# A change to a kernel

A Trainium2 kernel in raw Bass. Each change is traced through the code before it is run; then its result is given, and at the end why.

## The inputs

From the reference program:

~~~python
D_MODEL = 1024
BATCH = 1
SEQ = 1024
DEPTH = 1
MIX_WIDTH = D_MODEL
RWKV_WIDTH = MIX_WIDTH // 2
RWKV_HEAD_DIM = 64
RWKV_HEADS = RWKV_WIDTH // RWKV_HEAD_DIM
RWKV_DECAY_LORA = 64
RWKV_AAA_LORA = 64
RWKV_GATE_LORA = 128
RWKV_GN_EPS = 64e-5
GLA_WIDTH = MIX_WIDTH - RWKV_WIDTH
GLA_HEADS = 4
GLA_DV = GLA_WIDTH // GLA_HEADS
GLA_DK = GLA_DV // 2
GLA_KEY_WIDTH = GLA_HEADS * GLA_DK
GLA_GATE_LORA = 16
GLA_GATE_TEMP = 16.0
GLA_CHUNK = 64
CONV_WIDTH = 3
PLE_DIM = 256
D_FF = -(-8 * D_MODEL // (3 * 256)) * 256
NORM_EPS = 1e-6
RWKV_SPLITS = (RWKV_WIDTH, 2 * RWKV_WIDTH, 3 * RWKV_WIDTH,
               3 * RWKV_WIDTH + 2 * RWKV_DECAY_LORA,
               3 * RWKV_WIDTH + 2 * RWKV_DECAY_LORA + RWKV_AAA_LORA)
RWKV_IN_WIDTH = RWKV_SPLITS[-1] + RWKV_GATE_LORA
GLA_SPLITS = (2 * GLA_KEY_WIDTH + GLA_WIDTH, 2 * GLA_KEY_WIDTH + 2 * GLA_WIDTH)
GLA_IN_WIDTH = GLA_SPLITS[-1] + 2 * GLA_GATE_LORA
IN_WIDTH = RWKV_IN_WIDTH + GLA_IN_WIDTH
GRID_W = 64
def setup_inputs(seed=0):
    out = dict(first_inputs(seed))
    for name, value in second_inputs(seed + 1).items():
        if name != "x":
            out[name + "_2"] = value
    return out
def setup_inputs(seed=0):
    import zlib
    import numpy as np
    out = dict(_drawn_inputs(seed))
    spreads = {}
    factors = {'rwkv_ln_b': 5.857,
     'gla_a_up': 3.0,
     'ple_gate_b': 8.0,
     'ctx_2': 6.264,
     'c_ctx_2': 3.003,
     'b_ada_2': 3.407,
     'norm1_g_2': 8.0,
     'norm2_g_2': 22.074,
     'dw_bias_2': 36.919,
     'conv_ln_g_2': 51.803,
     'conv_ln_b_2': 47.371,
     'rpb_2': 25.1,
     'final_g_2': 21.769}
    for name, (base, spread) in spreads.items():
        noise = np.random.default_rng([zlib.crc32(name.encode()), seed]).standard_normal(out[name].shape)
        drawn = base * np.exp(spread * noise) if base else spread * noise
        out[name] = __import__('jax').numpy.asarray(drawn.astype(out[name].dtype))
    for name, factor in factors.items():
        out[name] = (out[name] * factor).astype(out[name].dtype)
    return out
~~~

## The kernel

This version passes the check below. Parts that the changes do not touch are left out, as marked.

~~~python
import math
from contextlib import ExitStack
import numpy as np
import concourse.bass as bass
from concourse import mybir
F32 = mybir.dt.float32
F32R = mybir.dt.float32r
ALU = mybir.AluOpType
ACTF = mybir.ActivationFunctionType
AX = mybir.AxisListType
PART = 128
TOK = 1024
HALF = 512
D = 1024
DC = D // PART
CH = 64
NBLK = TOK // PART
RW = 512
RPAIR = 4
LANES = 2 * RPAIR
# ... lines 21 to 27 stand in the diff
CTX = 256
HEADS = 8
GRID = 64
ROWS = TOK // GRID
WIN_R, WIN_C = 8, 16
RPB_R, RPB_C = 2 * WIN_R - 1, 2 * WIN_C - 1
# ... lines 34 to 37 left out
def constants():
    c = {}
    f = np.float32
    c["ident"] = np.eye(PART, dtype=f)
    t = np.arange(PART)
    same = (t[:, None] // CH) == (t[None, :] // CH)
    tri = np.zeros((2, PART, 2, PART), f)
    s, q = t[:, None], t[None, :]
    for d, (inc, exc) in enumerate((((s <= q), (s < q)), ((s >= q), (s > q)))):
# ... lines 47 to 66 stand in the diff
    m[:, 1, 0] = tt[:, None] > tt[None, :]
# ... lines 68 to 85 stand in the diff
    c["head_ones"] = hb.astype(f)
    c["head_sel"] = np.stack([t < CH, t >= CH], 1).astype(f)
    n = 16
    inv = (np.float32(10000.0) ** (-np.arange(n, dtype=f) / n)).astype(f)
    tok = np.arange(TOK)
    ch = np.arange(64)
    p = np.where((ch < 32)[:, None], (tok // GRID)[None, :], (tok % GRID)[None, :]).astype(f)
    ang = (p * inv[ch % n][:, None]).astype(f)
    sign = np.where((ch % 32) < 16, -1.0, 1.0).astype(f)[:, None]
    c["rope_cos"] = np.tile(np.cos(ang), (2, 1)).astype(f)
    c["rope_sin"] = np.tile(np.sin(ang) * sign, (2, 1)).astype(f)
    c["swap"] = (s == (q ^ 16)).astype(f)
    cs = np.clip(np.arange(GRID) - WIN_C // 2, 0, GRID - WIN_C)
    inside = (np.arange(GRID)[None, :] >= cs[:, None]) & (np.arange(GRID)[None, :] < cs[:, None] + WIN_C)
    c["col_mask"] = np.tile(np.where(inside, 0.0, NEG).astype(f), (2, 1))
    return c
class Count:
    real = False
    def __init__(self, nc, name, step):
        self.sem, self.step, self.n, self.at = nc.alloc_semaphore(name), step, 0, {}
    def one(self, *name):
        self.n += 1
        if name:
            self.at[name] = self.n
        return self.sem, self.step
# ... lines 111 to 123 left out
    def wait_ge(self, *marks):
        for counter, n in marks:
            if counter.real and n > self.seen.get(counter, 0):
                self.seen[counter] = n
                self.e.wait_ge(counter.sem, n * counter.step)
# ... lines 129 to 136 left out
def blk(n):
    return slice(n * PART, (n + 1) * PART)
def rep(ap, n):
    return ap.unsqueeze(1).to_broadcast([ap.shape[0], n] + list(ap.shape[1:]))
def rep_mid(ap, n):
    return ap.unsqueeze(2).to_broadcast([ap.shape[0], ap.shape[1], n, ap.shape[2]])
def rep_last(ap, n):
    return ap.to_broadcast([ap.shape[0], ap.shape[1], n])
H01 = [slice(0, 64), slice(64, 128)]
class Columns:
    def __init__(self):
        self.rows, self.at, self.n = [], {}, 0
    def add(self, name, ap2d):
        self.at[name] = self.n
        r = 0
        while r < ap2d.shape[0]:
            k = min(ap2d.shape[0] - r, PART - self.n % PART)
            self.rows.append((self.n, k, ap2d[r:r + k, :]))
            self.n += k
            r += k
class Kernel:
    def __init__(self, nc, ins, out):
# ... lines 159 to 161 left out
        self.act = self.engine("act", nc.scalar)
        self.dve = self.engine("dve", nc.vector)
        self.pool = self.engine("pool", nc.gpsimd)
        self.sp = self.engine("sp", nc.sync)
        self.engines = (self.pe, self.act, self.dve, self.pool, self.sp)
        self.t_misc, self.t_h, self.t_st, self.t_in = (self.transfer(n) for n in ("t_misc", "t_h", "t_st", "t_in"))
# ... lines 168 to 173 stand in the diff
        self.t_d = [self.transfer(f"t_d{n}") for n in range(2)]
        self.t_out = [self.transfer(f"t_out{n}") for n in range(2)]
        self.ps = nc.alloc_psum_tensor("ps", [PART, 8, HALF], F32)
        self.room, self.made, self.also = 0, 0, {}
        self.dram = {}
        for n, shape in (("h", (NBLK, PART, D)), ("rows", (4, D)), ("la", (NBLK, PART, 512)), ("sg", (2, NBLK + 1, PART, RW)), ("lo", (3, PART, TOK)),
                         ("nd", (2, LANES, PART, CH)), ("zd", (2, 8, 4, 2, 2, 16, 16)), ("v", (PART, 4, TOK)), ("y_gla", (PART, 4, TOK)),
                         ("rpb", (HEADS, RPB_R, GRID, PART))):
            self.dram[n] = nc.dram_tensor(f"{n}_dram", shape, F32, kind="Internal").ap()
# ... lines 183 to 186 left out
    def transfer(self, name):
        t = Count(self.nc, name, 16)
        self.counters.append(t)
        return t
    def sb(self, name, shape, dt=F32):
        n = 4
        for s in shape[1:]:
            n *= s
        self.made += 1
        t = self.nc.alloc_sbuf_tensor_at(f"{name}_{self.made}", shape, dt, offset=self.base + self.room)
        self.room += -(-n // 32) * 32
        assert self.base + self.room <= self.nc.sbuf_usable_end, (name, self.room)
        return t
# ... lines 200 to 204 left out
    def col(self, name, k=0, rows=PART):
        at = self.cols_at[name] + k
# ... lines 207 to 225 left out
        i, sb = self.i, self.sb
# ... lines 227 to 242 left out
        self.columns, self.cols_at, self.nt = c, c.at, -(-c.n // PART)
        self.base = -(-self.nc.sbuf_base // 32) * 32
        self.cols = sb("cols", [PART, self.nt * PART])
        self.ident, self.ones = sb("ident", [PART, PART]), sb("ones", [PART, PART])
# ... lines 247 to 250 left out
        self.rows = sb("rows", [PART, self.nt, PART])
        self.room = self.r0 = r0
        self.plan_block1()
        self.plan_tail()
    def plan_block1(self):
        sb = self.sb
        r0 = self.room
        self.room = self.nc.sbuf_usable_end // 32 * 32 - self.base - 20 * TOK
        self.aw, self.a_x, self.a_c = [sb("aw", [PART, HALF]) for k in range(4)], [sb("a_x", [PART, HALF]) for k in range(2)], [sb("a_c", [PART, HALF]) for k in range(2)]
        self.a_t = [sb("a_t", [PART, HALF]) for k in range(2)]
        self.room = r0
# ... lines 262 to 265 left out
        r2 = self.room
        self.room = r0
        self.B = sb("B1", [PART, DC, TOK])
        self.A = sb("A1", [PART, DC, TOK])
        self.room = r2
        self.g_qkv, self.g_gate = sb("g_qkv", [PART, 8, TOK]), sb("g_gate", [PART, 4, TOK])
        r3 = self.room
# ... lines 273 to 277 left out
        r5 = self.room
        self.g_la = sb("g_la", [PART, NBLK, 512])
        self.room = r3 - 4 * TOK * 4
        self.g_lb = sb("g_lb", [PART, NBLK, 512])
        self.room = r3 - 4 * TOK * 4
        self.x_w = [sb("x_w", [PART, DC, PART]) for k in range(2)]
# ... lines 284 to 296 stand in the diff
        self.room = r3 + 64 * TOK - 4 * TOK
        self.g_tmp = sb("g_tmp", [PART, 2, TOK])
        self.room = r2
        self.rkv = sb("r_rkv", [PART, 12, TOK])
        r4 = self.room
# ... lines 302 to 306 left out
        self.room = r4
# ... lines 308 to 313 left out
        self.room = r4
        self.tri, self.gram_mask = sb("tri", [PART, 2, 2 * PART]), sb("gram_mask", [PART, 2, 2, CH])
        self.lev_mask, self.eye, self.eye16 = sb("lev_mask", [PART, 2, 2, CH]), sb("eye", [PART, CH]), sb("eye16", [32, 2, 16, 16])
# ... lines 317 to 320 left out
        self.XT, self.S = ([sb(n, [PART, LANES, CH]) for k in range(2)] for n in ("s_XT", "s_S"))
        self.T, self.Rn, self.U = (sb(n, [PART, LANES, CH]) for n in ("s_T", "s_Rn", "s_U"))
        self.N16, self.Z16, self.tmp16 = sb("s_N16", [32, 2, 16, 16]), sb("s_Z16", [32, 2, 2, 16, 16]), sb("s_tmp16", [32, 128])
        self.F, self.last = [sb("s_F", [PART, LANES, 1]) for k in range(3)], sb("s_last", [PART, LANES, 1])
        self.room = r0 + 4 * TOK * 4
        self.NM, self.BK = [sb("s_NM", [PART, LANES, 2, CH]) for k in range(3)], sb("s_BK", [PART, LANES, 2, CH])
        self.room = r2 + 8 * TOK * 4
        self.VT = sb("s_VT", [PART, NSUB, 4, CH])
        self.room = r4
# ... lines 330 to 334 left out
        self.room = self.r0 + int(1024 * kb)
        return self.sb(name, shape, dt)
    def plan_tail(self):
        put, wide, rows = self.put, [PART, DC, TOK], [PART, NBLK, D]
        hf, row = [PART, DC, HALF], [PART, D]
        self.o_w, self.o_wh, self.ys = put(32, "o_w", [PART, DC, D]), put(140, "o_wh", [PART, DC, D], F32R), put(172, "ys_h", wide, F32R)
        self.o_wl, self.ys_l = put(32, "o_wl", [PART, DC, D], F32R), put(0, "ys_l", wide, F32R)
        self.H = put(64, "H", rows)
# ... lines 343 to 367 left out
        self.sc, self.P, self.PT = ([put(at + 3 * k, n, [PART, 768]) for k in range(2)] for n, at in (("sc", 0), ("P", 6), ("PT", 184)))
# ... lines 369 to 466 left out
        sp, w = self.sp, blocks[j]
# ... lines 468 to 488 left out
        pe, ps, begun = self.pe, self.ps, set()
# ... lines 490 to 515 left out
    def rsqrt_dve(self, tag, n, sums, op0, c0, op1=None, c1=None, src=None, dst=None):
# ... lines 517 to 547 left out
        sp = self.sp
        sp.e.dma_start(self.ident[:], self.i["k_ident"]).then_inc(*self.t_misc.one("ident"))
        sp.wait_ge(self.dve["zeroed"])
        for at, k, src in self.columns.rows:
# ... lines 552 to 590 left out
    def load_x_dve(self):
        dve, at = self.dve, self.cols_at["norm_mix_pre"]
# ... lines 593 to 607 left out
    def gla_in_sp(self):
        sp, i, blocks = self.sp, self.i, self.gla_blocks()
# ... lines 610 to 616 left out
        for d in range(2):
            sp.e.dma_start(self.g_aup[16 * d:16 * d + 16, 256 * d:256 * d + 256], i["gla_a_up"][0, d]).then_inc(*self.t_misc.one())
            sp.e.dma_start(self.g_ab[:, 256 * d:256 * d + 256], i["gla_a_b"][0, d:d + 1, :].to_broadcast([PART, 256])) \
                .then_inc(*self.t_misc.one("g_ab"))
# ... lines 621 to 627 left out
        sp.e.dma_start(self.dram["rpb"].rearrange("h r q c -> (h r) q c"), rep(self.rp[:], GRID)).then_inc(*self.t_h.one("rpb"))
        for j in range(7, 13):
            self.split_load_sp("g", self.w, blocks, j)
        sp.wait_ge(self.dve["la", 1])
        sp.e.dma_start(self.dram["la"].rearrange("n p c -> p n c"), self.g_la[:]).then_inc(*self.t_misc.one("la"))
        self.meet(sp, "gla_in", self.t_misc["la"], self.t_h["rpb"])
    def gla_in_pe(self):
        pe, blocks = self.pe, self.gla_blocks()
        def decays(t):
            pe.wait_ge(self.dve["alo"], self.t_misc["g_ab"], self.act["x_inv"])
# ... lines 638 to 641 left out
        after = {(j, 1): (lambda t=j - 2: decays(t)) for j in range(2, 6)}
        after[0, 1] = lambda: self.over_pe("x", NBLK, self.x_w[0][:].rearrange("p a b -> p (a b)"))
# ... lines 644 to 649 left out
    def gla_in_act(self):
        act, at, blocks = self.act, self.cols_at, self.gla_blocks()
        act.e.activation(self.cc[:, :, 0], self.cols[:, at["c_2"]:at["c_2"] + DC], ACTF.Silu).then_inc(*act.one())
        act.e.activation(self.cc[:, :, 1], self.cols[:, at["c_ctx"]:at["c_ctx"] + DC], ACTF.Silu).then_inc(*act.one("cc"))
# ... lines 654 to 660 left out
        act.e.activation(two(self.g_inv[:]), self.ps[:, 6:8, :], ACTF.Copy).then_inc(*act.one("x_inv"))
        act.wait_ge(act["cc"])
        hs = (slice(0, NBLK // 2), slice(NBLK // 2, NBLK))
        for j in range(13):
# ... lines 665 to 667 left out
            if 2 <= j < 10:
                act.wait_ge(self.dve["g_cv", j - 1])
                act.e.activation(self.g_qkv[:, j - 2, :], self.g_cv[(j - 1) % 2][:], ACTF.Silu).then_inc(*act.one("g_s", j - 1))
# ... lines 671 to 673 left out
            if j == 4:
                act.c.activation(self.g_qkv[:, 0:2, :], self.g_qkv[:, 0:2, :], ACTF.Copy, scale=CH ** -0.5).then_inc(*act.one())
            if j == 7:
                for n, h in enumerate(hs):
                    act.wait_ge(self.dve["lb", n])
                    act.e.activation(self.g_lb[:, h], self.g_lb[:, h], ACTF.Exp).then_inc(*act.one("lb", n))
# ... lines 680 to 686 left out
    def gla_in_dve(self):
        dve, blocks = self.dve, self.gla_blocks()
        la, lb = self.g_la, self.g_lb
# ... lines 690 to 701 left out
        for j in range(13):
            rows = 32 if j == 0 else PART
# ... lines 704 to 710 left out
            dve.c.tensor_tensor(two(to), self.bank2(j, rows), two(self.g_inv[0:rows]), ALU.mult).then_inc(*dve.one("g_read", j))
# ... lines 712 to 719 left out
            else:
                dve.at["g_cv", j] = dve.n
            for t in (2 * j - 4, 2 * j - 3) if 2 <= j < 6 else ():
                dve.wait_ge(self.pe["g_la", t], self.t_misc["g_ab"])
                dve.c.tensor_tensor(la[:, t], self.ps[:, 6 + t % 2, :], self.g_ab[:], ALU.add).then_inc(*dve.one("la0", t))
                dve.c.scalar_tensor_tensor(out=lb[:, t], in0=la[:, t], scalar=-1.0, in1=la[:, t], op0=ALU.mult, op1=ALU.min) \
                    .then_inc(*dve.one("lb", t // 4))
                dve.c.tensor_scalar(la[:, t], la[:, t], 0.0, None, ALU.min).then_inc(*dve.one())
            if j == 8:
                for n in range(2):
                    h = slice(4 * n, 4 * n + 4)
                    dve.wait_ge(self.act["ln", n])
                    dve.c.tensor_tensor(la[:, h], la[:, h], lb[:, h], ALU.subtract).then_inc(*dve.one("la", n))
            if j in (7, 8, 11):
                self.ada_bias_dve((7, 8, 11).index(j))
# ... lines 735 to 886 stand in the diff
        for h in range(4):
            pe.wait_ge(self.act["go_sq", h])
            self.token_sums_pe(self.g_tmp[:, h % 2, :], self.ones[:, 0:2], 16 * h, NBLK, "go_sums", h)
        for h in range(4):
            if h:
# ... lines 892 to 894 left out
    def gla_out_act(self):
        act = self.act
        for h in range(4):
            if h >= 2:
                act.wait_ge(self.pe["go_sums", h - 2])
            act.e.activation(self.g_tmp[:, h % 2, :], self.g_o[:, h, :], ACTF.Square).then_inc(*act.one("go_sq", h))
# ... lines 901 to 927 left out
    def rwkv_in_sp(self):
        sp, blocks = self.sp, self.rwkv_blocks()
# ... lines 930 to 932 left out
        sp.e.dma_start(self.dram["y_gla"], self.g_o[:]).then_inc(*self.t_keep.one("y_gla"))
# ... lines 934 to 936 left out
        sp.e.dma_start(self.dram["lo"][0], self.r_wlo[:]).then_inc(*self.t_st.one())
        sp.e.dma_start(self.dram["lo"][1, 0:CH], self.r_alo[:]).then_inc(*self.t_st.one())
        sp.e.dma_start(self.dram["lo"][2], self.r_sglo[:]).then_inc(*self.t_st.one("lo"))
# ... lines 940 to 944 left out
        after = {(j, 1): (lambda g=g: self.ada_sum_pe(g)) for g, j in zip(range(4, 11), (3, 5, 6, 8, 10, 11, 13))}
        after[0, 1] = lambda: self.over_pe("xr", NBLK, self.r_sh[1][:])
# ... lines 947 to 949 left out
    def rwkv_in_act(self):
        act, blocks = self.act, self.rwkv_blocks()
        act.wait_ge(self.pe["xr", "over"])
        act.e.activation(two(self.r_inv[:]), self.ps[:, 6:8, :], ACTF.Copy).then_inc(*act.one("xr_inv"))
# ... lines 954 to 967 left out
    def rwkv_in_dve(self):
# ... lines 969 to 974 left out
        for j in range(15):
            dst, mu, rows = self.rwkv_dst(j)
# ... lines 977 to 980 left out
            dve.c.tensor_tensor(two(z[0:rows, 1:TOK + 1]), self.bank2(j, rows), two(self.r_inv[0:rows]), ALU.mult).then_inc(*dve.one("r_read", j))
            dve.c.tensor_tensor(s[0:rows], z[0:rows, 0:TOK], z[0:rows, 2:TOK + 2], ALU.add).then_inc(*dve.one())
# ... lines 983 to 991 left out
    def rwkv_prep_sp(self):
        sp, i, sg = self.sp, self.i, self.dram["sg"]
        sp.e.dma_start(self.dram["v"], self.rkv[:, 8:12, :]).then_inc(*self.t_keep.one("v"))
        sp.wait_ge(self.dve["mod_rows"])
        sp.e.dma_start(self.dram["rows"].rearrange("r (c p) -> c r p", p=PART), self.mod_rows[:].rearrange("c (r p) -> c r p", p=PART)) \
            .then_inc(*self.t_b[0].one("rows"))
        for dst, src in ((self.r_wlo2[:], self.dram["lo"][0]), (self.r_alo2[:], self.dram["lo"][1, 0:CH]), (self.r_hsel[:], i["k_head_sel"]),
                         (self.r_aup[:], i["rwkv_a_up"][0])):
            sp.e.dma_start(dst, src).then_inc(*self.t_misc.one())
        sp.wait_ge(self.dve["wup0"])
        for d in range(2):
            sp.e.dma_start(self.r_wup[CH * d:CH * d + CH, d, :], i["rwkv_w_up"][0, d]).then_inc(*self.t_misc.one())
# ... lines 1004 to 1012 left out
        pe, ps = self.pe, self.ps
# ... lines 1014 to 1080 left out
        sp, i, sg, pe, dve = self.sp, self.i, self.dram["sg"], self.pe, self.dve
# ... lines 1082 to 1110 left out
    def hb(self, d, b, at=0):
# ... lines 1112 to 1130 left out
    def rwkv_scan_pe(self):
        pe, act, dve, ps = self.pe, self.act, self.dve, self.ps
# ... lines 1133 to 1141 left out
        for u in range(-2, NSUB):
            n, m = u + 2, u + 1
            if u >= 0:
                tok = [w[0] // CH for w in self.gla_where(u // 2, u % 2)]
                S, XT, AR, BKT, MM, NM = self.S[u % 2], self.XT[u % 2], self.AR[u % 3], self.BKT[u % 3], self.MM[u % 3], self.NM[u % 3]
# ... lines 1147 to 1222 left out
    def rwkv_scan_act(self):
        pe, act, dve, ps = self.pe, self.act, self.dve, self.ps
        L = [slice(0, 4), slice(4, 8)]
# ... lines 1226 to 1261 left out
    def substitute_dve(self, n):
# ... lines 1263 to 1267 left out
        N, Z = self.N16[:, 0], self.Z16[:, 0, 1]
        def both(x, second, first, rest):
            return bass.AP(tensor=x.tensor, offset=x.offset + first, ap=[x.ap[0], [second - first, 2]] + rest)
        for s in range(15):
# ... lines 1272 to 1274 left out
            rows = both(Z, zn + (q + 1) * 16, p, [[16, k], [1, s + 1]])
# ... lines 1276 to 1280 left out
    def rwkv_scan_dve(self):
        pe, act, dve, ps = self.pe, self.act, self.dve, self.ps
        L = [slice(0, 4), slice(4, 8)]
# ... lines 1284 to 1288 left out
        def products(n):
            t, AR, F = n // 2, self.AR[n % 3], self.F[n % 3]
            where = self.gla_where(t, n % 2)
            for d in range(2):
                tok, s = where[d]
                tc, W = slice(s * CH, (s + 1) * CH), slice(tok, tok + CH)
                last = s * CH + (CH - 1 if d == 0 else 0)
# ... lines 1296 to 1305 left out
                dve.c.tensor_copy(self.last[:, L[d]], self.Ei[:, L[d], last:last + 1]).then_inc(*dve.one("pr", n, d))
        products(0)
        for u in range(-2, NSUB):
# ... lines 1309 to 1315 left out
            if u >= 0:
                S, Sn = self.S[u % 2], self.S[(u + 1) % 2]
                for d in range(2):
                    dve.wait_ge(pe["ss", u, d])
                    dve.e.tensor_tensor(Sn[:, L[d]], S[:, L[d]], self.hb(d, 3), ALU.add).then_inc(*dve.one("S", u, d))
# ... lines 1321 to 1328 left out
            if u >= 0:
                for d in range(2):
                    tok = self.gla_where(u // 2, u % 2)[d][0]
                    yv = self.B[:, 0:4, tok:tok + CH]
# ... lines 1333 to 1351 left out
        sp, i = self.sp, self.i
# ... lines 1353 to 1366 left out
    def low_in_place(self, eng, low, x, high, *name):
        eng.e.tensor_tensor(low, x, high.bitcast(F32), ALU.subtract).then_inc(*eng.one(*name))
# ... lines 1369 to 1434 left out
        pe, act, dve, ps = self.pe, self.act, self.dve, self.ps
# ... lines 1436 to 1470 left out
        act.e.activation(junk, x, ACTF.Square, accum_out=self.st[:, 0, c]).then_inc(*act.one(tag, "sq", t))
# ... lines 1472 to 1509 left out
        sp, i = self.sp, self.i
# ... lines 1511 to 1577 left out
    def mlp_sp(self, tag, f, nblk, ups, down, first, rows=lambda: None):
        sp, pe = self.sp, self.pe
# ... lines 1580 to 1599 left out
    def part_act(self, high, x, *name):
        self.act.e.activation(high, x, ACTF.Copy).then_inc(*self.act.one(*name))
    def part_dve(self, low, x, high, *name):
        self.dve.e.tensor_tensor(low, x, high.bitcast(F32), ALU.subtract).then_inc(*self.dve.one(*name))
    def mlp_pe(self, tag, f, nblk, nb, x, read, turn, ready, between=lambda: None):
        pe, act, dve, ps = self.pe, self.act, self.dve, self.ps
# ... lines 1606 to 1660 left out
        last = downs(nblk - 1)
# ... lines 1662 to 1700 left out
    def mlp_dve(self, tag, f, nblk, finish, hidden, add, early, tail=lambda t: None):
# ... lines 1702 to 1760 left out
        sp, i, pe = self.sp, self.i, self.pe
# ... lines 1762 to 1962 left out
    def ada_gain_dve(self):
        dve, at = self.dve, self.cols_at
        for k, (g, sc, who) in enumerate((("norm1_g_2", 8, 0), ("norm1_g_2", 8, 1), ("norm2_g_2", 32, 0))):
# ... lines 1966 to 1972 left out
        sp, i, pe, act, dve = self.sp, self.i, self.pe, self.act, self.dve
# ... lines 1974 to 2020 left out
        pe, ps, act, dve = self.pe, self.ps, self.act, self.dve
# ... lines 2022 to 2024 left out
        after = {(j, 0): (lambda j=j: self.context_product_pe(j)) for j in range(12, 20)}
        after[0, 0] = lambda: self.hx_turn_pe(NBLK - 2)
        after[1, 0] = lambda: self.hx_turn_pe(NBLK - 1)
        after[1, 1] = self.context_pe
# ... lines 2029 to 2111 left out
        act, pe, dve, ps = self.act, self.pe, self.dve, self.ps
# ... lines 2113 to 2182 left out
        sp = self.sp
# ... lines 2184 to 2186 left out
    def attention_pe(self):
        pe, act, dve, ps = self.pe, self.act, self.dve, self.ps
# ... lines 2189 to 2207 left out
        def values(t, u):
            pr, rs = u % 4, self.windows(t)[u // 4][0]
# ... lines 2210 to 2239 left out
    def attention_act(self):
        pe, act, dve, ps = self.pe, self.act, self.dve, self.ps
# ... lines 2242 to 2262 left out
        def folded(t, n):
            act.wait_ge(pe["fold", t, n])
            tok = (2 * t + n) * GRID
            act.e.activation(self.Ya[:, :, tok:tok + GRID], ps[:, 7, 256 * n:256 * n + 256].rearrange("p (u c) -> p u c", u=4), ACTF.Copy) \
                .then_inc(*act.one("Y", t, n))
        for t in range(NBLK):
            for n in range(2):
                tok = (2 * t + n) * GRID
# ... lines 2271 to 2286 left out
    def attention_dve(self):
        pe, act, dve, ps = self.pe, self.act, self.dve, self.ps
# ... lines 2289 to 2291 left out
        for pr in range(4):
# ... lines 2293 to 2321 left out
        for t in range(NBLK):
            for n in range(2):
                tok = (2 * t + n) * GRID
# ... lines 2325 to 2338 left out
        sp, i = self.sp, self.i
# ... lines 2340 to 2368 left out
        dve, bank = self.dve, self.hn_bank(t)
# ... lines 2370 to 2435 left out
    def mlp2_sp(self):
        w1, w2 = self.i["w_mlp1_2"][0], self.i["w_mlp2_2"][0]
        def rows():
# ... lines 2439 to 2487 left out
        sp, out = self.sp, self.out.rearrange("b (n p) c -> n p (b c)", p=PART)
# ... lines 2489 to 2510 left out
~~~

## The check

Each version is built for the chip and then run in the instruction-level simulator with its race detector on. The run must end, and the outputs must be finite and agree with the reference within bounds. A version can fail by a data race, a semaphore race, a deadlock, NaN or inf, wrong values, a read of memory that it has not written, or a refusal by the build. The simulator fills memory that was never written with NaN and refuses most reads of bytes that still belong to an earlier tile.

## Change 1, to the kernel above

~~~diff
--- before.py
+++ after.py
@@ -21,7 +21,7 @@
 LEVELS = 6
 NSUB = 16
 GPAIR = 2
-GLEV = LEVELS + 1
+GLEV = LEVELS
 GSLOT = GLEV + 2
 DFF = 2816
 DFF2 = 4096
@@ -47,20 +47,22 @@
         tri[d, :, 0] = DECAY * np.where(same, inc.astype(f) - 0.5, 0)
         tri[d, :, 1] = DECAY * np.where(same, exc.astype(f) - 0.5, 0)
     c["tri"] = np.ascontiguousarray(tri.transpose(1, 0, 2, 3)).reshape(PART, -1)
-    g = np.zeros((2, PART, GSLOT, PART), f)
+    tt = np.arange(CH)
+    g, gm = np.zeros((2, CH, GSLOT, CH), f), np.zeros((2, CH, GLEV * CH + 1), f)
     for d in range(2):
-        pos = (t % CH) if d == 0 else (CH - 1 - t % CH)
+        pos = tt if d == 0 else CH - 1 - tt
         ps, pq = pos[:, None], pos[None, :]
-        for lev in range(1, GLEV):
-            w = 2 ** (lev - 1)
+        for lev in range(GLEV):
+            w = 2 ** lev
             mid = (pq // (2 * w)) * 2 * w + w
-            m = np.where(pq >= mid, (ps >= mid) & (ps <= pq), (ps > pq) & (ps < mid))
-            g[d, :, lev] = m & same
-        g[d, :, GLEV] = (ps <= pq) & same
-        g[d, :, GLEV + 1] = (ps > pq) & same
+            g[d, :, lev] = np.where(pq >= mid, (ps >= mid) & (ps <= pq), (ps > pq) & (ps < mid))
+            gm[d, :, lev * CH:(lev + 1) * CH] = (ps // (2 * w) == pq // (2 * w)) & (ps < mid) & ((pq >= mid) | ((ps == pq) & (pq == mid - 1)))
+        g[d, :, GLEV] = ps <= pq
+        g[d, :, GLEV + 1] = ps > pq
+        gm[d, :, GLEV * CH] = pos == CH - 1
     g /= 16.0
-    c["gsum"] = np.ascontiguousarray(g.transpose(1, 0, 2, 3)).reshape(PART, -1)
-    tt = np.arange(CH)
+    c["gsum"] = np.tile(g.transpose(1, 0, 2, 3).reshape(CH, -1), (2, 1))
+    c["gla_mask"] = np.tile(gm.transpose(1, 0, 2).reshape(CH, -1), (2, 1))
     m = np.zeros((CH, 2, 2, CH), f)
     m[:, 0, 0] = tt[:, None] < tt[None, :]
     m[:, 0, 1] = tt[:, None] <= tt[None, :]
@@ -68,18 +70,14 @@
     m[:, 1, 1] = tt[:, None] >= tt[None, :]
     c["gram_mask"] = np.tile(m.reshape(CH, -1), (2, 1))
     lm = np.zeros((CH, LEVELS, 2, CH), f)
-    gm = np.zeros((CH, 2, GLEV, CH), f)
     for d in range(2):
         pos = tt if d == 0 else CH - 1 - tt
-        gm[:, d, 0] = np.eye(CH)
         for lev in range(LEVELS):
             w = 2 ** lev
             blk = pos // (2 * w)
             late = (pos % (2 * w)) >= w
             lm[:, lev, d] = (blk[:, None] == blk[None, :]) & late[:, None] & ~late[None, :]
-            gm[:, d, lev + 1] = (blk[:, None] == blk[None, :]) & ~late[:, None] & late[None, :]
     c["lev_mask"] = np.tile(lm.reshape(CH, -1), (2, 1))
-    c["gla_mask"] = np.tile(gm.reshape(CH, -1), (2, 1))
     c["eye16"] = np.tile(np.eye(16, dtype=f).reshape(1, 1, 256), (32, 2, 1)).reshape(32, 512)
     c["stack_eye"] = np.tile(np.eye(CH, dtype=f), (2, 1))
     hb = (t[:, None] // CH) == (t[None, :] // CH)
@@ -168,6 +166,7 @@
         self.t_n, self.t_z, self.t_keep = (self.transfer(n) for n in ("t_n", "t_z", "t_keep"))
         self.t_k, self.t_r = ([self.transfer(f"{n}{k}") for k in range(8)] for n in ("t_k", "t_r"))
         self.t_b = [self.transfer(f"t_b{k}") for k in range(4)]
+        self.t_lat = [self.transfer(f"t_lat{k}") for k in range(2)]
         self.t_x = [self.transfer(f"t_x{k}") for k in range(3)]
         self.t_a = [self.transfer(f"t_a{k}") for k in range(4)]
         self.t_w = [self.transfer(f"t_w{n}") for n in range(2)]
@@ -284,13 +283,25 @@
         self.room = r5
         self.x_row = [sb("x_row", [PART, D]) for k in range(3)]
         self.room = r3
-        self.gsum, self.gmask = sb("gsum", [PART, 2, GSLOT, PART]), sb("gmask", [PART, 2, GLEV, CH])
-        self.g_lat, self.g_E = sb("g_lat", [PART, 2, 256]), sb("g_E", [PART, 4, GSLOT, PART])
-        self.g_Qs, self.g_Qe = sb("g_Qs", [PART, 4, GLEV, CH]), sb("g_Qe", [PART, 4, PART])
-        self.g_Kb = sb("g_Kb", [PART, 4, GLEV + 1, PART])
-        self.g_VT, self.g_KeT, self.g_VP = (sb(n, [PART, 4, PART]) for n in ("g_VT", "g_KeT", "g_VP"))
-        self.g_SM, self.g_Pc = sb("g_SM", [PART, 4, GLEV, CH]), sb("g_Pc", [PART, 4, CH])
-        self.g_Pb, self.g_S = sb("g_Pb", [PART, 4, PART]), sb("g_S", [PART, 4, PART])
+        self.g_VT = sb("g_VT", [PART, NSUB, 2, PART])
+        self.g_Qs, self.g_Kb = ([sb(n, [PART, 4, GLEV, CH]) for k in range(2)] for n in ("g_Qs", "g_Kb"))
+        r6 = self.room
+        self.g_SM = [sb("g_SM", [PART, 2, GLEV * CH + 1]) for d in range(2)]
+        self.g_qe = [sb("g_qe", [PART, 4, CH]) for k in range(3)]
+        self.g_ke, self.g_KeT, self.g_P = ([sb(n, [PART, 4, CH]) for k in range(2)] for n in ("g_ke", "g_KeT", "g_P"))
+        self.g_S = [sb("g_S", [PART, 4, PART]) for k in range(2)]
+        self.gsum, self.gmask, self.g_eye = sb("gsum", [PART, 2, GSLOT * CH], F32R), sb("gmask", [PART, 2, GLEV * CH + 1]), sb("g_eye", [PART, CH])
+        r7 = self.room
+        self.g_lat = [sb("g_lat", [PART, 2, 256]) for k in range(2)]
+        self.g_lah = [sb("g_lah", [PART, 2, 256], F32R) for k in range(2)]
+        self.g_last = [sb("g_last", [PART, 4, 1]) for k in range(3)]
+        self.room = r7
+        self.g_lal = [sb("g_lal", [PART, 2, 256], F32R) for k in range(2)]
+        self.room = r6
+        self.gsum_raw = sb("gsum_raw", [PART, 2 * GSLOT * CH])
+        self.room = r2 + 4 * 4 * TOK
+        self.g_E = [sb("g_E", [PART, 4, GSLOT, CH]) for k in range(2)]
+        self.room = r3 + 75 * TOK + TOK // 2
         self.g_o = sb("g_o", [PART, 4, TOK])
         self.room = r3 + 17 * TOK * 4 + 256
         self.rp = sb("b_rp", [HEADS * RPB_R, PART])
@@ -735,152 +746,187 @@
         self.ada_bias_dve(3)
         self.meet(dve, "gla_in")
     def gla_scan_sp(self):
-        sp, i = self.sp, self.i
-        sp.e.dma_start(self.gsum[:].rearrange("p a b c -> p (a b c)"), i["k_gsum"]).then_inc(*self.t_misc.one())
-        sp.e.dma_start(self.gmask[:].rearrange("p a b c -> p (a b c)"), i["k_gla_mask"]).then_inc(*self.t_misc.one("gmask"))
+        sp, i, la = self.sp, self.i, self.dram["la"]
+        sp.e.dma_start(self.g_eye[:], i["k_stack_eye"]).then_inc(*self.t_misc.one())
+        sp.e.dma_start(self.gsum_raw[:], i["k_gsum"]).then_inc(*self.t_misc.one())
+        sp.e.dma_start(self.gmask[:].rearrange("p a c -> p (a c)"), i["k_gla_mask"]).then_inc(*self.t_misc.one("gmask"))
         for t in range(NBLK):
-            if t:
-                sp.wait_ge(self.pe["gs", t - 1, 1, 1])
-            sp.e.dma_start(self.g_lat[:, 0, :], self.dram["la"][t, :, 0:256]).then_inc(*self.t_in.one())
-            sp.e.dma_start(self.g_lat[:, 1, :], self.dram["la"][7 - t, :, 256:512]).then_inc(*self.t_in.one("lat", t))
+            if t >= 2:
+                sp.wait_ge(self.pe["g_sum", 2 * t - 3, 1, 1])
+            sp.e.dma_start(self.g_lat[t % 2][:, 0, :], la[t, :, 0:256]).then_inc(*self.t_lat[t % 2].one())
+            sp.e.dma_start(self.g_lat[t % 2][:, 1, :], la[NBLK - 1 - t, :, 256:512]).then_inc(*self.t_lat[t % 2].one("lat", t))
         self.meet(sp, "gla_scan")
     @staticmethod
     def gla_where(t, sub):
         return [(t * PART + sub * CH, sub), ((NBLK - 1 - t) * PART + (1 - sub) * CH, 1 - sub)]
+    @staticmethod
+    def gla_chunk(u):
+        return (u, NSUB - 1 - u)
+    def gla_tokens(self, u, d):
+        at = self.gla_chunk(u)[d] * CH
+        return slice(at, at + CH)
+    def gla_sums_pe(self, g, pr):
+        pe, t = self.pe, g // 2
+        pe.wait_ge(self.pool["lal", t])
+        for d in range(2):
+            rows = H01[self.gla_chunk(g)[d] % 2]
+            if pr:
+                pe.wait_ge(self.act["g_E", g, 0, d])
+            elif g:
+                pe.wait_ge(self.act["g_E", g - 1, 1, d])
+            pe.e.matmul(self.ps[:, d, :], self.g_lah[t % 2][rows, d, blk(pr)], self.gsum[rows, d, :], start=True, stop=False)
+            pe.e.matmul(self.ps[:, d, :], self.g_lal[t % 2][rows, d, blk(pr)], self.gsum[rows, d, :], start=False, stop=True) \
+                .then_inc(*pe.one("g_sum", g, pr, d))
     def gla_scan_pe(self):
         pe, act, dve, pool, ps = self.pe, self.act, self.dve, self.pool, self.ps
-        pe.wait_ge(self.t_misc["gmask"], dve["gla0"], pool["Kb0"])
-        for t in range(NBLK):
-            pe.wait_ge(self.t_in["lat", t])
-            if t:
-                pe.wait_ge(dve["S", t - 1, 1, 1])
-            for d in range(2):
-                for pr in range(2):
-                    for s in range(2):
-                        mm = pe.e.matmul(ps[:, 4 * d + 2 * pr + s, :], self.g_lat[:, d, blk(pr)], self.gsum[:, d, 1 + 4 * s:5 + 4 * s, :],
+        for b in range(NBLK):
+            for c in range(2):
+                for l in range(2):
+                    for h, H in enumerate(H01):
+                        at = c * 256 + l * PART
+                        mm = pe.e.matmul(ps[H, b, at:at + PART], self.g_qkv[:, 4 + 2 * l + h, (2 * b + c) * CH:(2 * b + c + 1) * CH], self.ident[:],
                                          start=True, stop=True)
-                    mm.then_inc(*pe.one("gs", t, d, pr))
-            for sub in range(2):
+            mm.then_inc(*pe.one("g_VT", b))
+        pe.wait_ge(act["gsum"], act["g_VT", 3], dve["g_VT", 7], self.t_misc["gmask"])
+        for u in range(-2, NSUB):
+            n, g = u + 1, u + 2
+            if g < NSUB:
+                self.gla_sums_pe(g, 0)
+            if u >= 0:
+                qe, S, P, KeT, chunk = self.g_qe[u % 3], self.g_S[u % 2], self.g_P[u % 2], self.g_KeT[u % 2], self.gla_chunk(u)
+                if u:
+                    pe.wait_ge(act["g_o", u - 1] if u - 1 < NBLK else dve["g_o", u - 1])
                 for d in range(2):
-                    pe.wait_ge(pool["ke", t, sub, d], act["vd", t, sub, d], act["E", t, d, 1])
-                    if sub:
-                        pe.wait_ge(dve["S", t, 0, d])
+                    pe.wait_ge(pool["g_qe", u, d], dve["g_S", u - 1, d])
+                    pe.wait_ge(dve["g_P", u, d])
                     for l in range(2):
-                        pe.e.transpose(ps[:, 4 * d, blk(l)], self.g_Kb[:, 2 * d + l, GLEV, :], self.ident[:])
+                        for h, H in enumerate(H01):
+                            at = ps[:, 6, 256 * d + PART * l + CH * h:256 * d + PART * l + CH * (h + 1)]
+                            pe.e.matmul(at, S[H, 2 * d + l, :], qe[H, 2 * d + l, :], start=True, stop=False)
+                            mm = pe.e.matmul(at, self.g_VT[H, chunk[d], l, :], P[H, 2 * d + l, :], start=False, stop=True)
+                mm.then_inc(*pe.one("g_oo", u))
+                for d in range(2) if u + 1 < NSUB else ():
                     for l in range(2):
-                        tr = pe.e.transpose(ps[:, 4 * d, 256 + l * PART:256 + (l + 1) * PART], self.g_VT[:, 2 * d + l, :], self.ident[:])
-                    tr.then_inc(*pe.one("tr", t, sub, d))
+                        for H in H01:
+                            mm = pe.e.matmul(ps[H, 7, 256 * d + PART * l:256 * d + PART * (l + 1)], KeT[H, 2 * d + l, :], self.g_VT[H, chunk[d], l, :],
+                                             start=True, stop=True)
+                if u + 1 < NSUB:
+                    mm.then_inc(*pe.one("g_kv", u))
+            if g < NSUB:
+                self.gla_sums_pe(g, 1)
+            if 0 <= n < NSUB:
+                ke, Qs, Kb = self.g_ke[n % 2], self.g_Qs[n % 2], self.g_Kb[n % 2]
                 for d in range(2):
-                    pe.wait_ge(pool["qe", t, sub, d], dve["kd", t, sub, d])
+                    last = self.gla_tokens(n, d).start + (CH - 1, 0)[d]
+                    pe.wait_ge(pool["g_Qs", n, d], dve["g_Kb", n, d])
+                    if n:
+                        pe.wait_ge(dve["g_sm", n - 1, d])
+                    for l in range(2):
+                        for H in H01:
+                            pe.e.matmul(ps[H, 2 + 2 * d + l, 448:512], ke[H, 2 * d + l, :], self.g_eye[H, :], start=True, stop=True)
                     for l in range(2):
                         for v in range(GLEV):
                             for H in H01:
-                                mm = pe.e.matmul(ps[H, 4 * d + 1 + l, v * CH:(v + 1) * CH], self.g_Kb[:, 2 * d + l, v, H], self.g_Qs[:, 2 * d + l, v, :],
-                                                 start=True, stop=True)
-                    mm.then_inc(*pe.one("sc", t, sub, d))
-                for d in range(2):
-                    pe.wait_ge(act["VP", t, sub, d], act["Pb", t, sub, d])
-                    for l in range(2):
-                        pe.e.matmul(ps[:, 4 * d + 3, 256 + l * PART:256 + (l + 1) * PART], self.g_KeT[:, 2 * d + l, :], self.g_VP[:, 2 * d + l, :],
-                                    start=True, stop=True)
-                    for l in range(2):
-                        at = ps[:, 4 * d + 3, blk(l)]
-                        pe.e.matmul(at, self.g_VP[:, 2 * d + l, :], self.g_Pb[:, 2 * d + l, :], start=True, stop=False)
-                        mm = pe.e.matmul(at, self.g_S[:, 2 * d + l, :], self.g_Qe[:, 2 * d + l, :], start=False, stop=True)
-                    mm.then_inc(*pe.one("oo", t, sub, d))
+                                pe.e.matmul(ps[H, 2 + 2 * d + l, v * CH:(v + 1) * CH], Kb[H, 2 * d + l, v, :], Qs[H, 2 * d + l, v, :], start=True, stop=True)
+                        for H in H01:
+                            mm = pe.e.matmul(ps[H, 2 + 2 * d + l, GLEV * CH:GLEV * CH + 1], ke[H, 2 * d + l, :], self.g_qkv[H, l, last:last + 1],
+                                             start=True, stop=True)
+                    mm.then_inc(*pe.one("g_sc", n, d))
         self.meet(pe, "gla_scan")
+    def gla_high_act(self, t):
+        act = self.act
+        act.wait_ge(self.t_lat[t % 2]["lat", t])
+        if t >= 2:
+            act.wait_ge(self.pe["g_sum", 2 * t - 3, 1, 1])
+        self.part_act(self.g_lah[t % 2][:], self.g_lat[t % 2][:], "lah", t)
+    def gla_low_pool(self, t):
+        self.pool.wait_ge(self.act["lah", t])
+        self.low_in_place(self.pool, self.g_lal[t % 2][:], self.g_lat[t % 2][:], self.g_lah[t % 2][:], "lal", t)
     def gla_scan_act(self):
-        pe, act, dve, ps = self.pe, self.act, self.dve, self.ps
-        L = [slice(0, 2), slice(2, 4)]
-        act.wait_ge(dve["gla0"])
-        for t in range(NBLK):
-            if t:
-                act.wait_ge(dve["S", t - 1, 1, 1], self.pool["qe", t - 1, 1, 1])
-            for d in range(2):
-                for pr in range(2):
-                    b = 4 * d + 2 * pr
-                    act.wait_ge(pe["gs", t, d, pr])
-                    act.e.activation(self.g_E[:, 2 * d + pr, 1:GSLOT, :].rearrange("p a b -> p (a b)"),
-                                     ps[:, b:b + 2, :].rearrange("p a b -> p (a b)"), ACTF.Exp).then_inc(*act.one("E", t, d, pr))
-            for sub in range(2):
-                where = self.gla_where(t, sub)
-                for d in range(2):
-                    W = slice(where[d][0], where[d][0] + CH)
-                    if sub:
-                        act.wait_ge(pe["oo", t, 0, d])
-                    elif t:
-                        act.wait_ge(pe["oo", t - 1, 1, d])
-                    act.e.activation(self.g_VT[:, L[d]].rearrange("p l (h t) -> p (l h) t", h=2), self.g_qkv[:, 4:8, W], ACTF.Copy) \
-                        .then_inc(*act.one("vd", t, sub, d))
-                for d in range(2):
-                    act.wait_ge(pe["tr", t, sub, d])
-                    act.e.activation(self.g_KeT[:, L[d]].rearrange("p a b -> p (a b)"), ps[:, 4 * d, 0:256], ACTF.Copy).then_inc(*act.one())
-                    act.e.activation(self.g_VP[:, L[d]].rearrange("p a b -> p (a b)"), ps[:, 4 * d, 256:512], ACTF.Copy) \
-                        .then_inc(*act.one("VP", t, sub, d))
-                for d in range(2):
-                    act.wait_ge(dve["Pc", t, sub, d])
-                    for H in H01:
-                        act.e.activation(self.g_Pb[H, L[d], H], self.g_Pc[H, L[d]], ACTF.Copy).then_inc(*act.one("Pb", t, sub, d))
+        pe, act, dve, pool, ps = self.pe, self.act, self.dve, self.pool, self.ps
+        self.gla_high_act(0)
+        act.wait_ge(self.t_misc["gmask"])
+        self.part_act(self.gsum[:].rearrange("p a c -> p (a c)"), self.gsum_raw[:], "gsum")
+        for b in range(4):
+            act.wait_ge(pe["g_VT", b])
+            act.e.activation(self.g_VT[:, 2 * b:2 * b + 2].rearrange("p c l v -> p (c l v)"), ps[:, b, :], ACTF.Copy).then_inc(*act.one("g_VT", b))
+        act.wait_ge(pe["g_VT", NBLK - 1])
+        for u in range(-2, NSUB):
+            g = u + 2
+            for pr in range(2):
+                for d in range(2) if g < NSUB else ():
+                    act.wait_ge(pe["g_sum", g, pr, d])
+                    if g >= 2:
+                        act.wait_ge(dve["g_Kb", g - 2, d], pool["g_qe", g - 2, d])
+                    act.e.activation(self.g_E[g % 2][:, 2 * d + pr].rearrange("p a b -> p (a b)"), ps[:, d, :], ACTF.Exp).then_inc(*act.one("g_E", g, pr, d))
+                if pr == 0 and 0 <= u < NBLK:
+                    act.wait_ge(pe["g_oo", u])
+                    for d in range(2):
+                        act.e.activation(self.g_o[:, :, self.gla_tokens(u, d)], ps[:, 6, 256 * d:256 * d + 256].rearrange("p (a t) -> p a t", t=CH), ACTF.Copy) \
+                            .then_inc(*act.one("g_o", u))
+            if u % 2 and (u + 3) // 2 < NBLK:
+                self.gla_high_act((u + 3) // 2)
         self.meet(act, "gla_scan")
     def gla_scan_pool(self):
         pe, act, dve, pool = self.pe, self.act, self.dve, self.pool
         L = [slice(0, 2), slice(2, 4)]
-        pool.e.memset(self.g_Kb[:], 0.0).then_inc(*pool.one("Kb0"))
-        pool.wait_ge(dve["gla0"], pool["Kb0"])
-        for t in range(NBLK):
-            for sub in range(2):
-                where = self.gla_where(t, sub)
-                for d in range(2):
-                    tok, u = where[d]
-                    W, eu = slice(tok, tok + CH), self.g_E[:, L[d], :, u * CH:(u + 1) * CH]
-                    pool.wait_ge(act["E", t, d, 1])
-                    if sub or t:
-                        pool.wait_ge(pe["oo", t - 1 + sub, 1 - sub, d])
-                    for H in H01:
-                        pool.e.tensor_tensor(self.g_Kb[H, L[d], GLEV, H], self.g_qkv[H, 2:4, W], eu[H, :, GLEV + 1], ALU.mult) \
-                            .then_inc(*pool.one("ke", t, sub, d))
-                    for H in H01:
-                        pool.e.tensor_tensor(self.g_Qe[H, L[d], H], self.g_qkv[H, 0:2, W], eu[H, :, GLEV], ALU.mult) \
-                            .then_inc(*pool.one("qe", t, sub, d))
+        self.gla_low_pool(0)
+        for g in range(NSUB):
+            if g % 2 and (g + 1) // 2 < NBLK:
+                self.gla_low_pool((g + 1) // 2)
+            for d in range(2):
+                W, E = self.gla_tokens(g, d), self.g_E[g % 2][:, L[d]]
+                last = (CH - 1, 0)[d]
+                pool.wait_ge(act["g_E", g, 1, d])
+                if g >= 2:
+                    pool.wait_ge(pe["g_sc", g - 2, d])
+                pool.e.tensor_tensor(self.g_ke[g % 2][:, L[d]], self.g_qkv[:, 2:4, W], E[:, :, GLEV + 1], ALU.mult).then_inc(*pool.one())
+                pool.e.tensor_tensor(self.g_Qs[g % 2][:, L[d]], rep_mid(self.g_qkv[:, 0:2, W], GLEV), E[:, :, 0:GLEV], ALU.mult).then_inc(*pool.one("g_Qs", g, d))
+                if g >= 3:
+                    pool.wait_ge(dve["g_S", g - 3, d])
+                pool.e.tensor_copy(self.g_last[g % 3][:, L[d]], E[:, :, GLEV, last:last + 1]).then_inc(*pool.one())
+                pool.e.tensor_tensor(self.g_qe[g % 3][:, L[d]], self.g_qkv[:, 0:2, W], E[:, :, GLEV], ALU.mult).then_inc(*pool.one("g_qe", g, d))
         self.meet(pool, "gla_scan")
     def gla_scan_dve(self):
-        pe, act, dve, ps = self.pe, self.act, self.dve, self.ps
+        pe, act, dve, pool, ps = self.pe, self.act, self.dve, self.pool, self.ps
         L = [slice(0, 2), slice(2, 4)]
-        for x in (self.g_Qe[:], self.g_Pb[:], self.g_S[:], self.g_o[:]):
-            dve.e.memset(x, 0.0).then_inc(*dve.one())
-        dve.e.memset(self.g_E[:, :, 0, :], 1.0).then_inc(*dve.one("gla0"))
-        dve.wait_ge(self.pool["Kb0"], self.t_misc["gmask"], dve["gla0"])
-        for t in range(NBLK):
-            for sub in range(2):
-                where = self.gla_where(t, sub)
+        dve.e.memset(self.g_S[0][:], 0.0).then_inc(*dve.one("g_S", -1, 0))
+        dve.at["g_S", -1, 1] = dve.n
+        for b in range(4, NBLK):
+            dve.wait_ge(pe["g_VT", b])
+            dve.e.tensor_copy(self.g_VT[:, 2 * b:2 * b + 2].rearrange("p c l v -> p (c l v)"), ps[:, b, :]).then_inc(*dve.one("g_VT", b))
+        dve.wait_ge(act["gsum"], self.t_misc["gmask"])
+        for u in range(-2, NSUB):
+            n, g = u + 1, u + 2
+            if 0 <= u < NSUB - 1:
+                dve.wait_ge(pe["g_kv", u])
                 for d in range(2):
-                    tok, u = where[d]
-                    W, eu = slice(tok, tok + CH), self.g_E[:, L[d], :, u * CH:(u + 1) * CH]
-                    dve.wait_ge(act["E", t, d, 1])
-                    if sub or t:
-                        dve.wait_ge(pe["oo", t - 1 + sub, 1 - sub, d])
-                    dve.e.tensor_tensor(self.g_Qs[:, L[d]], rep_mid(self.g_qkv[:, 0:2, W], GLEV), eu[:, :, 0:GLEV], ALU.mult).then_inc(*dve.one())
-                    for H in H01:
-                        dve.e.tensor_tensor(self.g_Kb[H, L[d], 0:GLEV, H], rep_mid(self.g_qkv[H, 2:4, W], GLEV), eu[H, :, 0:GLEV], ALU.mult) \
-                            .then_inc(*dve.one("kd", t, sub, d))
+                    dve.wait_ge(pool["g_qe", u, d])
+                    for l in range(2 * d, 2 * d + 2):
+                        dve.c.scalar_tensor_tensor(out=self.g_S[(u + 1) % 2][:, l, :], in0=self.g_S[u % 2][:, l, :], scalar=self.g_last[u % 3][:, l],
+                                                   in1=ps[:, 7, PART * l:PART * (l + 1)], op0=ALU.mult, op1=ALU.add).then_inc(*dve.one("g_S", u, d))
+            if u >= NBLK:
+                dve.wait_ge(pe["g_oo", u])
                 for d in range(2):
-                    dve.wait_ge(pe["sc", t, sub, d])
-                    dve.e.tensor_tensor(self.g_SM[:, L[d]].rearrange("p l v t -> p l (v t)"), ps[:, 4 * d + 1:4 * d + 3, 0:GLEV * CH],
-                                        rep(self.gmask[:, d].rearrange("p v t -> p (v t)"), 2), ALU.mult).then_inc(*dve.one())
-                    if sub or t:
-                        dve.wait_ge(act["Pb", t - 1 + sub, 1 - sub, d])
-                    dve.c.tensor_reduce(self.g_Pc[:, L[d]], self.g_SM[:, L[d]].rearrange("p l v t -> p l t v"), AX.X, ALU.add) \
-                        .then_inc(*dve.one("Pc", t, sub, d))
-                for d in range(2):
-                    tok, u = where[d]
-                    last = u * CH + (CH - 1 if d == 0 else 0)
-                    yv = self.g_o[:, :, tok:tok + CH]
-                    dve.wait_ge(pe["oo", t, sub, d])
-                    dve.c.tensor_tensor(yv, yv, ps[:, 4 * d + 3, 0:256].rearrange("p (a t) -> p a t", t=CH), ALU.add).then_inc(*dve.one())
-                    dve.e.tensor_tensor(self.g_S[:, L[d]], self.g_S[:, L[d]], rep_last(self.g_E[:, L[d], GLEV, last:last + 1], PART), ALU.mult) \
-                        .then_inc(*dve.one())
-                    dve.c.tensor_tensor(self.g_S[:, L[d]], self.g_S[:, L[d]], ps[:, 4 * d + 3, 256:512].rearrange("p (a b) -> p a b", a=2), ALU.add) \
-                        .then_inc(*dve.one("S", t, sub, d))
+                    y = self.g_o[:, :, self.gla_tokens(u, d)]
+                    dve.wait_ge(act["g_o", NSUB - 1 - u])
+                    dve.e.tensor_tensor(y, y, ps[:, 6, 256 * d:256 * d + 256].rearrange("p (a t) -> p a t", t=CH), ALU.add).then_inc(*dve.one("g_o", u))
+            for d in range(2) if 0 <= n < NSUB else ():
+                SM, P, banks = self.g_SM[d], self.g_P[n % 2][:, L[d]], slice(2 + 2 * d, 4 + 2 * d)
+                last = (CH - 1, 0)[d]
+                dve.wait_ge(pe["g_sc", n, d])
+                dve.e.tensor_copy(self.g_KeT[n % 2][:, L[d]], ps[:, banks, 448:512]).then_inc(*dve.one())
+                dve.c.tensor_tensor(SM[:], ps[:, banks, 0:GLEV * CH + 1], rep(self.gmask[:, d], 2), ALU.mult).then_inc(*dve.one("g_sm", n, d))
+                a, b, c = (SM[:, :, k * 2 * CH:(k + 1) * 2 * CH] for k in range(3))
+                dve.c.tensor_tensor(a, a, b, ALU.add).then_inc(*dve.one())
+                dve.c.tensor_tensor(a, a, c, ALU.add).then_inc(*dve.one())
+                dve.c.tensor_tensor(P, a[:, :, 0:CH], a[:, :, CH:2 * CH], ALU.add).then_inc(*dve.one())
+                dve.c.tensor_tensor(P[:, :, last:last + 1], P[:, :, last:last + 1], SM[:, :, GLEV * CH:GLEV * CH + 1], ALU.add).then_inc(*dve.one("g_P", n, d))
+            for d in range(2) if g < NSUB else ():
+                W = self.gla_tokens(g, d)
+                dve.wait_ge(act["g_E", g, 1, d])
+                dve.e.tensor_tensor(self.g_Kb[g % 2][:, L[d]], rep_mid(self.g_qkv[:, 2:4, W], GLEV), self.g_E[g % 2][:, L[d], 0:GLEV], ALU.mult) \
+                    .then_inc(*dve.one("g_Kb", g, d))
         self.meet(dve, "gla_scan")
     def gla_out_pe(self):
         pe = self.pe
~~~

### Trace

1. The diff, hunk by hunk.
- `GLEV` goes from 7 to 6, so `GSLOT` = 8.
- Constants: `gsum` becomes [128, 2·512], `gla_mask` [128, 2·385], with the diagonal folded into the level masks plus one extra column.
- The old `gm` construction is removed.
- New DMA counters `t_lat[0..1]`.
- SBUF plan: `g_VT` for all chunks, double and triple buffers, `g_lal` aliased on `g_lat`, `gsum_raw` on `g_SM[0]` and part of `g_SM[1]`, `g_E` on `g_qkv[:, 4:8]`, `g_o` moved.
- `gla_scan_sp`: three `t_misc` loads, `g_lat` by parity.
- `gla_scan_pe`: banks 0..7 for VT, then banks 0,1 sums, 2..5 scores, 6 output, 7 kv.
- `gla_scan_act`, `gla_scan_pool`, `gla_scan_dve` are rewritten as a pipeline, ACT and DVE over `u` = -2..15, Pool over `g` = 0..15.

2. Layout in bytes from r3. `g_VT` 16384, `g_Qs` and `g_Kb` 24576, so r6 = 40960. `g_SM` is 2·385·4 = 3080, padded 3104, twice 6208. `g_qe` 3072, `g_ke`/`g_KeT`/`g_P` 6144, `g_S` 4096, `gsum` 4096, `gmask` 3104, `g_eye` 256, so r7 = 67936. `g_lat` 4096, `g_lah` 4096, `g_last` 96 end at 76224. `g_o` starts at 75·1024+512 = 77312 and ends at 93696. `rp` starts at 17·4096+256 = 69888, inside `g_lat[0]`'s tail and `g_lat[1]`; its store is closed by `meet(sp, "gla_in", ..., self.t_h["rpb"])`. `g_tmp` at 61440..69632 is clear of `g_o`. Whether r3+93696 fits under `sbuf_usable_end`, and what later phases place over the moved `g_o`, is in lines left out.

3. Does `g_E` overwrite V early? `g_E` is 2·8192 = 16384 bytes, exactly `g_qkv[:, 4:8]`. PE's last read of V is in block b = 7, and ACT has `act.wait_ge(pe["g_VT", NBLK - 1])` before any Exp. Matmuls complete in program order, which covers all eight blocks. `gsum_raw` is read by ACT's `"gsum"` copy; DVE waits `act["gsum"]` before writing `SM`.

4. `g_lat`/`g_lal` reuse. SP at t=2 waits `pe["g_sum", 1, 1, 1]`, the last matmul reading `g_lal[0]` (g=1, t=0). ACT's `gla_high_act(2)` carries the same wait before rewriting `g_lah[0]`. t=7 waits g=11, the last reader of t=5. `t_lat[k]["lat", t]` is waited at 32, 64, ..., the full count each time, with nothing newer in flight. `t_misc["gmask"]` follows all three loads. ACT issues `lah` 1 at u=-1 after the Exps of g=1; Pool computes `lal` 1 at its g=1; PE needs it at g=2. That chain has no cycle.

5. Banks after the VT phase. PE waits `act["g_VT", 3]` and `dve["g_VT", 7]` before reuse. Sums into bank d wait `act["g_E", g-1, 1, d]` (pr 0) or `act["g_E", g, 0, d]` (pr 1). Each bank d sees one row tile per g, and the switch of row tile at the next g sits behind that semaphore.

6. Bank 6 against its readers. PE at u waits `act["g_o", u-1]` up to u=8, `dve["g_o", u-1]` after; each name is overwritten by the d=1 instruction, so both halves are covered. DVE at u=8 adds into chunks 8 and 7, written by ACT at u=7: `act["g_o", NSUB - 1 - u]` = 7. At u=15, chunks 15 and 0 come from ACT u=0. Each chunk is written before it is added to.

7. Bank 7 against DVE. PE at u waits `dve["g_S", u-1, d]` for both d in the output loop, ahead of the kv matmuls. DVE's read of bank 7 for u-1 is therefore finished. At u=15 no kv is issued and `"g_S", 14` exists.

8. SBUF double buffers. `g_E[g%2]`: ACT waits `dve["g_Kb", g-2]` and `pool["g_qe", g-2]`, the last readers. `g_Kb[g%2]`: DVE has already waited `pe["g_sc", g-1]`, later than the reader g-2. `g_P[n%2]` and `g_KeT[n%2]`: readers are PE's u = n-2, before `g_sc` n in PE order. `g_qe[g%3]`, `g_last[g%3]`: `dve["g_S", g-3, d]` follows `pe["g_kv", g-3]`, which follows `g_oo`. For g=15 that is `g_S` 12, defined. `g_S[(u+1)%2]`: its reader `g_oo` u-1 precedes `g_kv` u. These all close on a printed wait.

9. Score banks 2..5. PE waits `dve["g_sm", n-1, d]`, which follows the `g_KeT` copy on `dve.c`. For `H` = 0:64 the operands sit on partitions 0:64 and the output on `ps[0:64]`; for 64:128 both move. The two row tiles share a bank but write different quadrants. The kv matmuls into `ps[H, 7, ...]` have the same shape. Every one has `start=True, stop=True`, so cleared bits do no harm. Columns 385..447 are neither written nor read here.

10. Do two row tiles write one bank × quadrant in the output matmuls? The target is `at = ps[:, 6, 256*d + PART*l + CH*h : ...]`, all 128 partitions of bank 6.
- d=0, l=0, h=0: `matmul(at, S[0:64, 0, :], qe[0:64, 0, :])` and `matmul(at, g_VT[0:64, ...], P[0:64, ...])`, K = 64 on array rows 0..63, columns 0:64 of bank 6.
- h=1 follows directly: operands `S[64:128]`, `qe[64:128]`, array rows 64..127, columns 64:128 of the same bank, same four quadrants.
The tile row follows the operands' start partition, so these are different row tiles. The Trainium skill, page "PSUM — Partial Sum Buffer", states that different row tiles may not access one bank at once, that software must synchronise them, and that such writes into one bank × quadrant raise the collision error; disjoint columns do not help. The page "TensorE: Matmul & The Clock Gate" states that matmuls on distinct row groups run concurrently. The only waits in this loop (`pool["g_qe"]`, `dve["g_S"]`, `dve["g_P"]`) stand before the l and h loops, and the only increment, `"g_oo"`, after all sixteen matmuls. Nothing separates h=0 from h=1. The removed code used K = 128 block-diagonal operands here, one row tile. The conflict occurs at u=0 on every schedule.

11. Flags in bank 6. Each pair (start, then accumulate) is issued in program order before the next `start=True`, so values would be right apart from the conflict.

12. Masks. Level `lev` places the diagonal at pos = mid-1 with an empty sum, exp(0) = 1. Pos p gets it at exactly the level where p mod 2w = w-1, the count of its trailing ones; p=63 has none and uses column 384, where `ke` at the last token has decay 1. For pq < mid the mask admits only ps = pq = mid-1. The sum a+b+c, then halves, covers six levels. No value fault shows.

13. Operand legality. ACT writes `g_lah` and `gsum` as F32R, and Pool writes F32R `g_lal` over `g_lat` element for element. `gsum` values are 0 or 1/16, exact. Pool touches no PSUM. Whether F32R matmuls with K = 64 at partition 64, or the N = 1 matmul, are refused: the Trainium skill does not say.

14. Weighing. The cross-engine waits close, the aliases are ordered, and the arithmetic agrees. The fault that stands is step 10: two row tiles writing bank 6 on the same quadrants with no semaphore, certain from u=0. A build refusal over space or F32R would come earlier but has no support in the printed lines. The forecast is a PSUM bank conflict reported as a data race.

Verdict before the run: it fails with a data race (chance of passing: 30 in 100).

### Result

The version failed with a data race.

~~~text
PsumBankConflict: PSUM bank conflict (core 0): PE WRITE(ps) and the earlier PE WRITE(ps) both use PSUM bank 6, partitions 0-31, and nothing orders them: the earlier instruction is PE instruction #889 and engine PE is only synchronized with PE instructions through #851. PSUM collision: two Tensor Engine matmuls from different row tiles (stationary operands at SBUF partitions 0 and 64, tiling mode 64x128) write the same PSUM bank quadrant (partitions 0-127 and 0-127) without ordering. The PE array runs different row tiles of one tiling mode concurrently; on trn2 this is NRT error 1004 (PSUM_COLLISION) at 4 or more fp32 columns per matmul and silently wrong sums at 1-2 columns.
Prior Instruction I-2376 :  PE Matmult out=[dt.float32@ps_set+3072:[[4096, 128], [1, 64]]] in=[dt.float32@g_P_62_110_set:[[256, 64], [1, 64]], dt.float32@g_VT_48_96_set:[[4096, 64], [1, 128]]] start_tensor_calc=False stop_tensor_calc=True tile_size=(64, 128) tile_position=(0, 0) 
Current Instruction I-2377 :  PE Matmult out=[dt.float32@ps_set+3136:[[4096, 128], [1, 64]]] in=[dt.float32@g_qe_55_103_set+16384:[[256, 64], [1, 64]], dt.float32@g_S_64_112_set+32768:[[512, 64], [1, 128]]] start_tensor_calc=True stop_tensor_calc=False tile_size=(64, 128) tile_position=(64, 0) 
~~~

## Why change 1 failed

Another version passed the same check. Against the failing version:

~~~diff
--- before.py
+++ after.py
@@ -765,6 +765,10 @@
     def gla_tokens(self, u, d):
         at = self.gla_chunk(u)[d] * CH
         return slice(at, at + CH)
+    def gla_out_of(self, u, d):
+        return self.g_o[:].rearrange("p (l h) t -> p h l t", h=2)[:, :, :, self.gla_tokens(u, d)]
+    def gla_made(self, d):
+        return self.ps[:, 6:8, PART * d:PART * (d + 1)].rearrange("p h (l t) -> p h l t", t=CH)
     def gla_sums_pe(self, g, pr):
         pe, t = self.pe, g // 2
         pe.wait_ge(self.pool["lal", t])
@@ -801,14 +805,14 @@
                     pe.wait_ge(dve["g_P", u, d])
                     for l in range(2):
                         for h, H in enumerate(H01):
-                            at = ps[:, 6, 256 * d + PART * l + CH * h:256 * d + PART * l + CH * (h + 1)]
+                            at = ps[:, 6 + h, PART * d + CH * l:PART * d + CH * (l + 1)]
                             pe.e.matmul(at, S[H, 2 * d + l, :], qe[H, 2 * d + l, :], start=True, stop=False)
                             mm = pe.e.matmul(at, self.g_VT[H, chunk[d], l, :], P[H, 2 * d + l, :], start=False, stop=True)
                 mm.then_inc(*pe.one("g_oo", u))
                 for d in range(2) if u + 1 < NSUB else ():
                     for l in range(2):
                         for H in H01:
-                            mm = pe.e.matmul(ps[H, 7, 256 * d + PART * l:256 * d + PART * (l + 1)], KeT[H, 2 * d + l, :], self.g_VT[H, chunk[d], l, :],
+                            mm = pe.e.matmul(ps[H, 6 + d, 256 + PART * l:256 + PART * (l + 1)], KeT[H, 2 * d + l, :], self.g_VT[H, chunk[d], l, :],
                                              start=True, stop=True)
                 if u + 1 < NSUB:
                     mm.then_inc(*pe.one("g_kv", u))
@@ -860,9 +864,9 @@
                         act.wait_ge(dve["g_Kb", g - 2, d], pool["g_qe", g - 2, d])
                     act.e.activation(self.g_E[g % 2][:, 2 * d + pr].rearrange("p a b -> p (a b)"), ps[:, d, :], ACTF.Exp).then_inc(*act.one("g_E", g, pr, d))
                 if pr == 0 and 0 <= u < NBLK:
-                    act.wait_ge(pe["g_oo", u])
+                    act.wait_ge(dve["g_S", u, 1])
                     for d in range(2):
-                        act.e.activation(self.g_o[:, :, self.gla_tokens(u, d)], ps[:, 6, 256 * d:256 * d + 256].rearrange("p (a t) -> p a t", t=CH), ACTF.Copy) \
+                        act.e.activation(self.gla_out_of(u, d), self.gla_made(d), ACTF.Copy) \
                             .then_inc(*act.one("g_o", u))
             if u % 2 and (u + 3) // 2 < NBLK:
                 self.gla_high_act((u + 3) // 2)
@@ -904,13 +908,13 @@
                     dve.wait_ge(pool["g_qe", u, d])
                     for l in range(2 * d, 2 * d + 2):
                         dve.c.scalar_tensor_tensor(out=self.g_S[(u + 1) % 2][:, l, :], in0=self.g_S[u % 2][:, l, :], scalar=self.g_last[u % 3][:, l],
-                                                   in1=ps[:, 7, PART * l:PART * (l + 1)], op0=ALU.mult, op1=ALU.add).then_inc(*dve.one("g_S", u, d))
+                                                   in1=ps[:, 6 + d, 256 + PART * (l % 2):256 + PART * (l % 2 + 1)], op0=ALU.mult, op1=ALU.add).then_inc(*dve.one("g_S", u, d))
             if u >= NBLK:
                 dve.wait_ge(pe["g_oo", u])
                 for d in range(2):
-                    y = self.g_o[:, :, self.gla_tokens(u, d)]
+                    y = self.gla_out_of(u, d)
                     dve.wait_ge(act["g_o", NSUB - 1 - u])
-                    dve.e.tensor_tensor(y, y, ps[:, 6, 256 * d:256 * d + 256].rearrange("p (a t) -> p a t", t=CH), ALU.add).then_inc(*dve.one("g_o", u))
+                    dve.e.tensor_tensor(y, y, self.gla_made(d), ALU.add).then_inc(*dve.one("g_o", u))
             for d in range(2) if 0 <= n < NSUB else ():
                 SM, P, banks = self.g_SM[d], self.g_P[n % 2][:, L[d]], slice(2 + 2 * d, 4 + 2 * d)
                 last = (CH - 1, 0)[d]
~~~

In `gla_scan_pe`, `at = ps[:, 6, 256 * d + PART * l + CH * h:...]` sends both values of `h` into bank 6 on all 128 partitions, while the operands `S[H, ...]`, `qe[H, ...]`, `g_VT[H, ...]`, `P[H, ...]` start at partition 0 or 64. I-2376 writes offset 3072 = 6·512 from `tile_position=(0, 0)`. I-2377 writes 3136 = 3072 + 64 from `(64, 0)`. That is d=0, l=0, h=0 then h=1, at u=0 (`g_VT` is read at offset 0, chunk 0), with no wait between.

The rule is in the message and in the Trainium skill, "PSUM — Partial Sum Buffer": different row tiles of one tiling mode must not write one bank × quadrant unsynchronised. The earlier kernel used 128-row block-diagonal operands (`g_Pb`, `g_Qe`), so one row tile.

The repair's `ps[:, 6 + h, ...]` gives each row tile its own bank, a real cure for this pair. `gla_made` and `gla_out_of` follow the new layout. The kv products move to columns 256:512 of `6 + d`, and ACT waits `dve["g_S", u, 1]`, which keeps its read apart from the kv writes and DVE's reads. Those 64-partition kv writes now follow the other row tile's output writes unsynchronised, likely in another tiling mode.

At 64 columns a chip would report error 1004 (not run).

The trace in hindsight. The forecast was right, by the real cause. Step 10 decided it: it named the h=0 and h=1 matmuls of d=0, l=0 in bank 6, the pair the message prints.

The passing version keeps the SBUF plan, the masks and the F32R operands. That settles, for the build and simulator only, step 2's doubt about `g_o` ending at r3+93696 and step 13's doubts about K = 64 F32R matmuls and the N = 1 matmul. Step 2's closing of `rp` rested on what `meet` does, which is in left-out lines. The trace named no second fault.

To carry over. When a change replaces 128-row operands by slices starting at partitions 0 and 64, check each matmul's output bank and partitions: two row tiles of one tiling mode that write the same bank × quadrant need separate banks or quadrants, operands on one row tile, or a wait or an explicit drain between them, even on disjoint columns.
